# A change to a kernel

A Trainium2 kernel in raw Bass. Each change is traced through the code before it is run; then its result is given, and at the end why.

## The inputs

From the reference program:

~~~python
D_MODEL = 1024
BATCH = 1
SEQ = 256
DEPTH = 2
CTX_LEN = 256
GRID_W = 64
EPS = 1e-6
MLA_HEADS = 4
MLA_Q_RANK = 256
MLA_KV_RANK = 128
MLA_NOPE = 64
MLA_ROPE = 32
MLA_V = 64
ROPE_BASE = 10000.0
Q_BLOCK = 128
NA_HEADS = 4
NA_DIM = 64
NA_KR = 8
NA_KC = 16
ML_HEADS = 4
ML_QK = 64
ML_V = 128
ML_CHUNK = 128
N_EXPERTS = 16
D_EXPERT = 1024
EC_FACTOR = 2
MLA_W = MLA_HEADS * MLA_V
NA_W = NA_HEADS * NA_DIM
ML_W = ML_HEADS * ML_V
IN_SIZES = (MLA_Q_RANK, MLA_KV_RANK, MLA_ROPE,
            NA_W, NA_W, NA_W,
            ML_HEADS * ML_QK, ML_HEADS * ML_QK, ML_W, ML_W, 4 * ML_HEADS,
            3 * D_MODEL)
D_IN = sum(IN_SIZES)
kernel_name = 'hybrid_mla_natten_mlstm_ecmoe_diffusion'
_drawn_inputs = setup_inputs
def setup_inputs(seed: int = 0) -> dict:
    key = jax.random.key(seed)
    ks = iter(jax.random.split(key, 32))
    nrm = lambda shape, scale: jax.random.normal(next(ks), shape, jnp.float32) * scale
    L, D = DEPTH, D_MODEL
    f_bias = jnp.linspace(3.0, 6.0, ML_HEADS)
    gate_base = jnp.concatenate([jnp.zeros(ML_HEADS), f_bias, jnp.zeros(ML_HEADS), f_bias])
    return {
        'x': nrm((BATCH, SEQ, D), 1.0),
        'c': nrm((BATCH, D), 1.0),
        'ctx': nrm((BATCH, CTX_LEN, D), 1.0),
        'c_ctx': nrm((D,), 1.0),
        'w_mod': nrm((L, D, 6 * D), 0.5 * D ** -0.5),
        'b_mod': nrm((L, 6 * D), 0.02),
        'g_pre1': 1.0 + nrm((L, D), 0.02),
        'g_post1': 1.0 + nrm((L, D), 0.02),
        'g_pre2': 1.0 + nrm((L, D), 0.02),
        'g_post2': 1.0 + nrm((L, D), 0.02),
        'w_in': nrm((L, D, D_IN), D ** -0.5),
        'g_q': 1.0 + nrm((L, MLA_Q_RANK), 0.02),
        'g_kv': 1.0 + nrm((L, MLA_KV_RANK), 0.02),
        'w_uq': nrm((L, MLA_Q_RANK, MLA_HEADS, MLA_NOPE + MLA_ROPE), MLA_Q_RANK ** -0.5),
        'w_ukv': nrm((L, MLA_KV_RANK, MLA_HEADS, MLA_NOPE + MLA_V), MLA_KV_RANK ** -0.5),
        'rpb': nrm((L, NA_HEADS, 2 * NA_KR - 1, 2 * NA_KC - 1), 0.1),
        'b_ml_gates': gate_base + nrm((L, 4 * ML_HEADS), 0.1),
        'g_ml': 1.0 + nrm((L, ML_W), 0.02),
        'w_br_mla': nrm((L, MLA_W, D), MLA_W ** -0.5),
        'w_br_na': nrm((L, NA_W, D), NA_W ** -0.5),
        'w_br_ml': nrm((L, ML_W, D), ML_W ** -0.5),
        'w_out': nrm((L, D, D), D ** -0.5),
        'w_router': nrm((L, D, N_EXPERTS), D ** -0.5),
        'w_e1': nrm((L, N_EXPERTS, D, D_EXPERT), D ** -0.5),
        'w_e3': nrm((L, N_EXPERTS, D, D_EXPERT), D ** -0.5),
        'w_e2': nrm((L, N_EXPERTS, D_EXPERT, D), D_EXPERT ** -0.5),
    }
def setup_inputs(seed=0):
    import zlib
    import numpy as np
    out = dict(_drawn_inputs(seed))
    spreads = {}
    factors = {'g_post2': 3.091, 'g_q': 7.716, 'g_kv': 2.715, 'rpb': 5.281}
    for name, (base, spread) in spreads.items():
        noise = np.random.default_rng([zlib.crc32(name.encode()), seed]).standard_normal(out[name].shape)
        drawn = base * np.exp(spread * noise) if base else spread * noise
        out[name] = jnp.asarray(drawn.astype(out[name].dtype))
    for name, factor in factors.items():
        out[name] = (out[name] * factor).astype(out[name].dtype)
    return out
~~~

## The kernel

This version passes the check below. Parts that the changes do not touch are left out, as marked.

~~~python
from contextlib import ExitStack
import numpy as np
import concourse.bass as bass
from concourse import mybir
F32 = mybir.dt.float32
ALU = mybir.AluOpType
ACT = mybir.ActivationFunctionType
AX = mybir.AxisListType
P = 128
D = 1024
KD = D // P
CTX = 256
SEQ = 256
T = CTX + SEQ
EPS = 1e-6
NEG = -1e30
GRID_W = 64
HEADS = 4
# ... lines 19 to 21 left out
QK = NOPE + ROPE
NA_KR, NA_KC = 8, 16
RPB_R, RPB_C = 2 * NA_KR - 1, 2 * NA_KC - 1
ML_V = 128
# ... lines 26 to 32 stand in the diff
C_MQ, C_MK, C_MV, C_MO, C_MG, C_BG = 1184, 1440, 1696, 2208, 2720, 2736
MOD_GROUPS = [(l, g) for l in range(2) for g in range(3)]
def rope_table():
    t = np.arange(SEQ)
# ... lines 37 to 43 left out
class Layer:
    def __init__(self, n):
# ... lines 46 to 49 left out
        self.tq = slice(self.t0, T)
        self.nt = len(self.chunks)
        self.ns = len(self.streams)
        self.units = [(kind, 2 * hp + i, t) for kind in ("mla", "na") for hp in range(HEADS // 2) for t in self.chunks
# ... lines 54 to 57 left out
        self.NW = D // self.NT
UNITS0, PAIRS0 = 32, 8
LAYER0 = dict(
    params_mg=16, params=64, wgp_ready=1, wuqr_ready=1, v_ones=1, rel_loaded=16 * 2 * HEADS, rel_ready=1,
    n1_rstd=4, n1_xn=4, n1_tr=KD, n1_lat=KD, n1_ctx=KD, n2_rstd=4, router_scaled=1, shift_ready=1, xt_lo=4, xt_hi=4, xt_act=4, xt_dve=4,
    abs_f=1, log1p=1, rows_ready=1, rows_tr=1, cols_ready=1, sc_ready=HEADS, e1_ready=4 * PAIRS0,
# ... lines 64 to 70 stand in the diff
    hid_ready=N_EXP, hid_tr=N_EXP, hidT_ready=N_EXP, y_taken=N_EXP,
    scattered=32, ya_added=25, post2_squared=4,
)
def before(name, l):
    return LAYER0[name] * l
# ... lines 76 to 79 left out
def weight_loads(layer):
    loads = [("mod", *MOD_GROUPS[0], k) for k in range(KD)] if layer == 0 else []
    for c, ks in zip((C_MQ, C_MK, C_MV, C_MV + BLK, C_NQ, C_NK, C_NV), FIRST_SUMMED):
# ... lines 83 to 91 left out
    for jp in range(KD // 2):
# ... lines 93 to 102 left out
def ring_loads(layer):
    return [w for w in weight_loads(layer) if w[0] != "branch"]
# ... lines 105 to 123 left out
def pj_index(l, name):
    if l == 0 and name in ("gate_parts", "mq0"):
        return int(name == "gate_parts")
    return l * len(PROJECTIONS) + PROJECTIONS.index(name)
GROUPS = N_EXP // GROUP
EXPERT_LOADS = []
for _e in range(N_EXP + 1):
    if _e < N_EXP:
        EXPERT_LOADS += [(_e, m, q) for m in range(2) for q in range(4)]
    if _e:
        EXPERT_LOADS += [(_e - 1, 2, q) for q in range(4)]
BASE = []
_n = 0
# ... lines 137 to 146 stand in the diff
    for l in range(2):
        spare = [None] * len(ring_loads(l)) + [SPARE[l].get(j) for j in range(len(EXPERT_LOADS))]
        for name in spare:
            slot = name
            if name is None:
                slot, turn = turn % SLOTS, turn + 1
            count[slot] = count.get(slot, 0) + 1
            PREVIOUS.append(last.get(slot))
            last[slot] = len(SLOT_OF)
# ... lines 156 to 161 stand in the diff
    order = [(w, None) for w in weight_loads(l)]
    experts = [(("expert", l, *a), j) for j, a in enumerate(EXPERT_LOADS)]
    def pick(js):
        return [experts[j] for j in js]
# ... lines 166 to 175 stand in the diff
             rpb, b_ml_gates, g_ml, w_br_mla, w_br_na, w_br_ml, w_out, w_router, w_e1, w_e3, w_e2, rope, out):
    with ExitStack() as stack:
        def sb(name, *shape):
            return stack.enter_context(nc.sbuf_tensor(name, [P, *shape], F32))
        sems = {}
        def sem(name):
            if name not in sems:
                sems[name] = stack.enter_context(nc.semaphore(name))
            return sems[name]
# ... lines 185 to 190 stand in the diff
            return rows[:, 2 - 2 * l + (g - 1 if l == 0 else 2 - g), :]
        ident = sb("ident", P)
        ones = sb("ones", P)
        mixer_consts = sb("mixer_consts", 2176)
        mask_f = mixer_consts[:, 0:512]
        mask_b = mixer_consts[:, 512:1152]
        wukv = mixer_consts[:, 1152:1664].rearrange("p (a n) -> p a n", a=2)
        rope_t = mixer_consts[:, 1664:2176].rearrange("p (a n) -> p a n", a=2)
        iota = sb("iota", CAP)
        wuq = sb("wuq", 2, HEADS, QK + ROPE)
        wrt = sb("wrt", KD, 2 * N_EXP)
        sum4 = sb("sum4", ROPE)
        sum4_turned = sb("sum4_turned", ROPE)
        mgw = sb("mgw", KD, 32)
# ... lines 205 to 210 left out
        pick = sb("pick", 2, 32)
# ... lines 212 to 216 left out
        def view(at, *dims):
            n = int(np.prod(dims))
            assert at + n <= ARENA, (at, dims)
            v = arena[:, at:at + n]
            if len(dims) == 1:
                return v
            names = "abcde"[:len(dims)]
            return v.rearrange(f"p ({' '.join(names)}) -> p {' '.join(names)}",
                               **{k: d for k, d in zip(names, dims)})
        hT = view(0, KD, T)
        mT = view(4096, HEADS, T)
# ... lines 228 to 231 left out
        aT = {"mla": view(6144, 2, T), "na": view(7168, 2, T)}
# ... lines 233 to 258 left out
        early = [view(at, T) for at in (10240, 10752, 11264, 11776, 21520, 22032)]
# ... lines 260 to 263 left out
        merged = view(8192, KD, T)
        sg_m = [view(14352 + 512 * b, T) for b in range(3)]
        tmp_m = view(15888, T)
# ... lines 267 to 279 left out
        G2s = [view(8192, 2, D), view(7168, 2, D)]
        junk2 = view(18432, D)
# ... lines 282 to 288 left out
        msk = view(22912, SEQ)
        csum = view(23168, SEQ)
        pmT = view(23424, 2, 32)
        shl = view(23488, 2, N_EXP)
# ... lines 293 to 304 stand in the diff
                       "xst1": view(10240, SLOT), "merged_end": view(10240, SLOT), "gains": view(19968, SLOT)}
        def w_slot(n):
            s = SLOT_OF[n]
            return spare_slots[s] if isinstance(s, str) else ring[:, s, :]
        def landed(n):
            return sem(f"weights_landed_{SLOT_OF[n]}")
        maxima = nc.dram_tensor("maxima", [2, 2 * HEADS, T], F32)
        used = sem("weights_used")
# ... lines 313 to 315 left out
        def _(sp):
            for s, src in ((1, x), (0, ctx)):
                sp.dma_start(X[:, 2 * s:2 * s + 2, :], src.rearrange("a (c p) d -> p (a c) d", p=P)).then_inc(sem("x_loaded"), 16)
            sp.dma_start(vrow[0:8, :], c.rearrange("a (k p) -> (a k) p", p=P)).then_inc(small, 16)
            sp.dma_start(vrow[8:16, :], c_ctx.rearrange("(k p) -> k p", p=P)).then_inc(small, 16)
            sp.dma_start(vrow[16:20, :], g_q.rearrange("l (k p) -> (l k) p", p=P)).then_inc(small, 16)
            sp.dma_start(vrow[20:22, :], g_kv).then_inc(small, 16)
            sp.dma_start(vrow[22:30, :], g_ml.rearrange("l (k p) -> (l k) p", p=P)).then_inc(small, 16)
            sp.dma_start(rope_t[64:96, :, :], rope).then_inc(small, 16)
            def spare_free(l, name):
                if name[:3] == "mix" and name[3:].isdigit():
# ... lines 327 to 332 stand in the diff
                    sp.wait_ge(sem("roped"), before("roped", l) + 1)
                    sp.wait_ge(sem("proj_ready"), pj_index(l, "v3") + 1)
                elif name == "old_rows":
                    sp.wait_ge(sem("mod_tr"), 6)
                elif name == "ya0":
                    if l:
                        sp.wait_ge(sem("merged"), before("merged", l) + KD)
                    else:
                        sp.wait_ge(sem("x_post1"), 2)
                elif name in ("ya1", "gains"):
                    sp.wait_ge(sem("x_post1"), before("x_post1", l) + layers[l].nt)
                elif name == "yg":
                    sp.wait_ge(sem("n2_rstd"), before("n2_rstd", l) + layers[l].nt)
                    sp.wait_ge(sem("mod_summed"), 4)
                elif name == "xst1":
                    sp.wait_ge(sem("logit_parts"), before("logit_parts", l) + 2)
                else:
                    sp.wait_ge(sem("wo_ready"), before("wo_ready", l) + 4 * layers[l].nt)
            def load(n, dst, src):
                if isinstance(SLOT_OF[n], str):
                    spare_free(0 if n < BASE[1] else 1, SLOT_OF[n])
                elif PREVIOUS[n] is not None:
                    sp.wait_ge(used, PREVIOUS[n] + 1)
                sp.dma_start(dst, src).then_inc(landed(n), 16)
            for l in range(2):
                n_ring, n_expert = BASE[l], BASE[l] + len(ring_loads(l))
                for (kind, lw, *a), j in issue_order(l):
                    if kind == "mod4":
                        sp.wait_ge(sem("mg_branch"), 24)
                        if a[0] >= 4:
                            sp.wait_ge(sem("mod_part"), 3 * KD + a[0] - 3)
# ... lines 364 to 368 left out
                    if kind == "branch":
                        jp = a[0]
# ... lines 371 to 373 left out
                            sp.wait_ge(sem("mg_branch"), before("mg_branch", l) + 6 * (jp - 1))
                        cols = slice(jp * BLK, (jp + 1) * BLK)
# ... lines 376 to 380 left out
                    if kind == "max":
                        L, half = layers[l], a[0]
                        if half == 0:
                            sp.wait_ge(sem("rows_ready"), before("rows_ready", l) + 1)
                            for d in range(2):
                                dst = maxima[l].rearrange("(h d) t -> d h t", d=2)[d][:, L.tq]
# ... lines 387 to 409 left out
        def _(pool):
            done = [0]
            def own(ins):
                done[0] += 1
                ins.then_inc(sem("pool_own"), 1)
                pool.wait_ge(sem("pool_own"), done[0])
# ... lines 416 to 427 left out
            def mod_rows_load(o):
# ... lines 429 to 431 left out
                gains = {0: (None, g_pre1), 1: (g_post1, None), 2: (g_pre2, g_post2)}[g]
# ... lines 433 to 449 left out
            def mod_rows(o):
                mod_rows_load(o)
                mod_rows_wait()
# ... lines 453 to 501 left out
            def rope_weights(l):
# ... lines 503 to 507 left out
                pool.nop().then_inc(sem("wuqr_ready"), 1)
# ... lines 509 to 515 left out
            def rel_bias(l):
                pool.wait_ge(sem("sc_ready"), before("sc_ready", l) + HEADS)
                for r in range(2):
                    for h in range(HEADS):
                        at = ((l * HEADS + h) * RPB_R + NA_KR - 1 - 2 - r) * RPB_C + NA_KC - GRID_W
                        src = bass.AP(rpb.tensor, at, [[1, GRID_W], [RPB_C, 6], [1, GRID_W]])
                        pool.dma_start(BT[64 * r:64 * r + 64, h, :, :], src).then_inc(sem("rel_loaded"), 16)
                pool.wait_ge(sem("rel_loaded"), before("rel_loaded", l) + 16 * 2 * HEADS)
                half = NA_KC // 2
# ... lines 525 to 531 left out
                pool.nop().then_inc(sem("rel_ready"), 1)
# ... lines 533 to 540 left out
            gates_weights(0)
            v_ones(0)
            params_mla(0)
            mod_rows(1)
# ... lines 545 to 553 stand in the diff
                for s in layers[l].streams:
                    for kh in range(2):
                        ks = slice(4 * kh, 4 * kh + 4)
                        sc = modT[:, l, SC2 // 2, :, 2 * (SC2 % 2) + kh, s:s + 1]
                        sh = modT[:, l, SH2 // 2, :, 2 * (SH2 % 2) + kh, s:s + 1]
                        own(pool.tensor_tensor(wrs[:, s, ks, :], wrt[:, ks, :], sc.to_broadcast([P, 4, 2 * N_EXP]), ALU.mult))
                        own(pool.tensor_tensor(wsh[:, s, ks, :], wrt[:, ks, 0:N_EXP], sh.to_broadcast([P, 4, N_EXP]), ALU.mult))
                pool.nop().then_inc(sem("router_scaled"), 1)
            for l, L in enumerate(layers):
# ... lines 563 to 570 left out
                for g in range(GROUPS):
# ... lines 572 to 580 left out
                    pool.nop().then_inc(sem("weighted"), 1)
                    if g == 0:
                        pool.wait_ge(used, expert_load(l, 3, 0, 3) + 1 if l else expert_load(l, 2, 0, 3) + 1)
# ... lines 584 to 590 left out
        def _(pe):
            taken = [0]
            def next_slot():
                n = taken[0]
                taken[0] += 1
                pe.wait_ge(landed(n), 16 * USE[n])
                return w_slot(n)
# ... lines 598 to 608 left out
            def mods_done(l, u):
                mods = mods_summed(l, u - 2) + mods_summed(l, u - 1)
                if mods:
                    o, k = mods[-1]
                    pe.wait_ge(sem("mod_part"), KD * (o - 1) + k + 1)
                taken[0] += len(mods)
                return len(mods)
# ... lines 616 to 624 left out
            def merge_mods(l, u):
                if l == 0 and u == 7:
                    mod_turn(1)
                for o, first in SUMMED[l].items():
                    if u == first + KD:
                        mod_sum(o, mod_acc)
                    if u == first + KD + 2:
                        mod_turn(o)
            def mod_turn(o):
                l, g = MOD_GROUPS[o]
                src = mod_tmp[:, :] if g == 0 else gate_row(l, g)
# ... lines 636 to 638 left out
                for b in range(4):
                    cols = slice(128 * b, 128 * b + 128) if g == 0 else paired(b)
# ... lines 641 to 670 left out
                mm.then_inc(sem("proj_ready"), 1)
                slot_done[0] += release
            def blk(w, n=BLK):
                return w[:, 0:KD * n].rearrange("p (k n) -> p k n", k=KD)
# ... lines 675 to 680 left out
            for l, L in enumerate(layers):
                tq = L.tq
# ... lines 683 to 708 left out
                        pe.wait_ge(sem("n1_lat"), k + 1)
                        pe.wait_ge(sem("n1_ctx"), k + 1)
                        mm = pe.matmul(ps[:, PROJECTION_BANK[pj_index(0, "mq0")], :], w[:, k, 0:P], hT[:, k, :],
                                       start=k == 0, stop=k == KD - 1)
                    mm.then_inc(sem("proj_ready"), 1)
# ... lines 714 to 723 left out
                    mm.then_inc(sem("proj_ready"), 1)
# ... lines 725 to 835 left out
                    .then_inc(sem("proj_ready"), 1)
# ... lines 837 to 880 left out
                def turn(i):
                    kind, h, t = L.units[i]
                    nk_ = 4 if t >= 2 else 2
# ... lines 884 to 889 left out
                def values(i):
                    kind, h, t = L.units[i]
                    nk_ = 4 if t >= 2 else 2
# ... lines 893 to 895 left out
                        pe.wait_ge(sem("attn_o"), before("attn_o", l) + i // 2 - 1)
# ... lines 897 to 900 left out
                    mm.then_inc(sem("attn_v"), 1)
                def gate_products(n0, n1):
                    for n in range(n0, n1):
# ... lines 904 to 914 left out
                        if k == KD - 1:
                            mm.then_inc(sem("proj_ready"), 1)
                        if n % (2 * KD) == 0:
                            mm.then_inc(used, 1)
# ... lines 919 to 921 left out
                for i in range(nu + 2):
# ... lines 923 to 928 left out
                    if i < nu:
                        if i < nu // 2:
                            score(i)
                        elif i % 2 == 0:
# ... lines 933 to 935 left out
                    if 1 <= i <= nu:
                        turn(i - 1)
                    if i >= 3 and i % 2:
                        values(i - 3)
# ... lines 940 to 974 stand in the diff
                        for half in range(2):
                            g = si * 2 + half
                            if which == 1 and g >= 2:
                                pe.wait_ge(sem("g1_taken"), before("g1_taken", l) + g - 1)
                            r = 32 * ((2 if which == 2 else 0) + half) + s
                            pe.matmul(ps[:, gate_bank(which, g), :], ident[:, r:r + 1].to_broadcast([P, P]), row,
                                      start=True, stop=True).then_inc(sem(f"g{which}_ready"), 1)
                pe.wait_ge(sem("merged"), before("merged", l) + KD)
                wo = [blk(next_slot()) for nb in range(D // BLK)]
                o = 0
                for t in L.chunks:
                    for nb in range(D // BLK):
# ... lines 987 to 995 left out
                        for k in range(KD):
                            mm = pe.matmul(ps[:, o % 6, 0:BLK], merged[:, k, t * P:(t + 1) * P], wo[nb][:, k, :],
                                           start=k == 0, stop=k == KD - 1)
                            if k == 0 and t == L.chunks[-1] and nb:
                                mm.then_inc(used, 1)
# ... lines 1001 to 1008 left out
                pe.nop().then_inc(used, 1)
# ... lines 1010 to 1102 left out
                def scatter(g):
# ... lines 1104 to 1106 left out
                    for o in range(NB_):
                        si, c2, half = o // 4, (o // 2) % 2, o % 2
# ... lines 1109 to 1112 left out
                def sums_into_banks(os):
                    for o in os:
                        si, c2, half = o // 4, (o // 2) % 2, o % 2
# ... lines 1116 to 1118 left out
                def last_scatter():
                    pe.wait_ge(sem("y_taken"), before("y_taken", l) + N_EXP)
                    pe.wait_ge(sem("y_half"), l + 1)
                    for o in range(NB_):
                        si, c2, half = o // 4, (o // 2) % 2, o % 2
# ... lines 1124 to 1208 left out
        def _(act):
            done = [0]
            def own(ins):
                done[0] += 1
                ins.then_inc(sem("act_own"), 1)
                act.wait_ge(sem("act_own"), done[0])
            def copy(o, i):
                return act.activation(o, i, ACT.Copy)
# ... lines 1217 to 1221 left out
            def mod_cols(o):
                l, g = MOD_GROUPS[o]
                act.wait_ge(sem("mod_tr"), o + 1)
                src = ps[:, 7, :].rearrange("p (b j r) -> p b j r", b=4, r=32)[:, :, :, 0:2]
# ... lines 1226 to 1242 left out
                act.wait_ge(sem("proj_ready"), i + 1)
# ... lines 1244 to 1257 left out
            for l, L in enumerate(layers):
                tq, nt = L.tq, L.nt
# ... lines 1260 to 1272 left out
                            .then_inc(sem("n1_ctx"), 1)
# ... lines 1274 to 1338 left out
                for j, (name, n_) in ((1, ("ckv_sum", P)), (0, ("cq_sum", Q_RANK))):
                    b = bank(l, name)
                    cols = tq if j == 0 else slice(0, T)
# ... lines 1342 to 1361 left out
                def pt_copy(i):
                    n_ = T if L.units[i][2] >= 2 else CTX
                    act.wait_ge(sem("attn_tr"), before("attn_tr", l) + i + 1)
                    if i >= 2:
                        act.wait_ge(sem("attn_v"), before("attn_v", l) + i // 2)
                    copy(PT[i % 2][:, 0:n_], ps[:, 2 + i % 2, 0:n_]).then_inc(sem("attn_pt"), 1)
                nu = len(L.units)
                for i in range(nu + 1):
                    if i < nu:
                        n_ = T if L.units[i][2] >= 2 else CTX
# ... lines 1372 to 1376 left out
                    if i >= 1:
                        pt_copy(i - 1)
                    for f in range(6):
                        if i < nu and gate_step(f, nu) == i:
# ... lines 1381 to 1393 stand in the diff
                        mod_cols(5 if l else 2)
                exp_ln()
                def gate_rows_taken(which, G):
                    for si, s in enumerate(L.streams):
                        for half in range(2):
                            act.wait_ge(sem(f"g{which}_ready"), before(f"g{which}_ready", l) + 2 * si + half + 1)
                            copy(G[:, s, 512 * half:512 * half + 512], ps[:, gate_bank(which, 2 * si + half), :]).then_inc(sem(f"g{which}_taken"), 1)
                def post_stat(which, t, y, junk):
                    own(act.activation(junk, y, ACT.Square, accum_out=stat[:, 40 + t:41 + t]))
                    rstd(stat[:, 40 + t:41 + t], stat[:, 40 + t:41 + t], D).then_inc(sem(f"post{which}_rstd"), 1)
                o = 0
                for j, t in enumerate(L.chunks):
# ... lines 1406 to 1419 left out
                    rstd(stat[:, 40 + t:41 + t], stat[:, 40 + t:41 + t], D).then_inc(sem("post1_rstd"), 1)
# ... lines 1421 to 1424 left out
                def parts_taken(js, n):
                    cols = slice(L.chunks[js[0]] * P, (L.chunks[js[-1]] + 1) * P)
                    act.wait_ge(sem("logit_parts"), before("logit_parts", l) + n)
                    copy(lgT[:, cols], ps[:, parts_bank(L, js[-1]), cols]).then_inc(sem("lgT_ready"), 1)
# ... lines 1429 to 1520 left out
        def _(dve):
            done = [0]
            def own(ins):
                done[0] += 1
                ins.then_inc(sem("dve_own"), 1)
                dve.wait_ge(sem("dve_own"), done[0])
            def mod_row(o):
                l, g = MOD_GROUPS[o]
                dst = mod_tmp[:, :] if g == 0 else gate_row(l, g)
# ... lines 1530 to 1554 left out
            def mod4_part(k):
# ... lines 1556 to 1559 left out
                for j in range(4):
                    cols = slice(512 * j, 512 * j + 512)
# ... lines 1562 to 1582 left out
            for l, L in enumerate(layers):
                tq, nt = L.tq, L.nt
# ... lines 1585 to 1596 left out
                            .then_inc(sem("n1_lat"), 1)
# ... lines 1598 to 1613 left out
                for d in range(2):
                    rows = slice(32 * d, 32 * d + 32)
# ... lines 1616 to 1723 left out
                dve.wait_ge(sem("proj_taken"), pj_index(l, "q3") + 1)
# ... lines 1725 to 1727 left out
                dve.tensor_tensor(ql, ql, qrt[64:96, :, :], ALU.add).then_inc(sem("roped"), 1)
# ... lines 1729 to 1747 left out
                def head(i):
                    kind, h, t = L.units[i]
                    dve.wait_ge(sem("attn_v"), before("attn_v", l) + i // 2 + 1)
                    to, o = aT[kind][:, h // 2, t * P:(t + 1) * P], ps[:, 4 + i // 2 % 2, 0:P]
                    if kind == "na":
                        to, o = turned_rows(to), o.rearrange("p (r c) -> p r c", c=GRID_W)
                    dve.tensor_copy(to, o).then_inc(sem("attn_o"), 1)
                nu = len(L.units)
                for i in range(nu + 3):
                    if 1 <= i <= nu:
                        normalise(i - 1)
                    if i < nu // 2:
                        row_max(i)
                    elif i < nu and i % 2 == 0:
                        row_max(i)
# ... lines 1763 to 1780 stand in the diff
                        else:
# ... lines 1782 to 1789 stand in the diff
                    s = t // 2
                    if t % 2 == 0:
                        dve.wait_ge(sem(f"g{which}_taken"), before(f"g{which}_taken", l) + 2 * L.streams.index(s) + 2)
                    dve.wait_ge(sem(f"post{which}_rstd"), before(f"post{which}_rstd", l) + j + 1)
                    own(dve.scalar_tensor_tensor(out=tmp, in0=Y[:, t, :], scalar=stat[:, 40 + t:41 + t], in1=G[:, s, :],
                                                 op0=ALU.mult, op1=ALU.mult))
                    dve.tensor_tensor(X[:, t, :], X[:, t, :], tmp, ALU.add).then_inc(sem(f"x_post{which}"), 1)
# ... lines 1797 to 1802 left out
                def post1(j, t):
                    s = t // 2
                    if t % 2 == 0:
                        dve.wait_ge(sem("g1_taken"), before("g1_taken", l) + 2 * L.streams.index(s) + 2)
                    for nb in range(4):
                        o = 4 * j + nb
                        cols = slice(nb * BLK, (nb + 1) * BLK)
                        dve.wait_ge(sem("wo_squared"), before("wo_squared", l) + o + 1)
                        if nb == 3 and j == nt - 1:
                            dve.wait_ge(sem("shift_ready"), l + 1)
                            dve.tensor_reduce(shl[:, 0:ns, :], ps[:, 6, 0:P * ns].rearrange("p (s k e) -> p s e k", s=ns, k=KD),
                                              AX.X, ALU.add).then_inc(sem("shift_taken"), 1)
# ... lines 1815 to 1817 left out
                        dve.tensor_tensor(Ym[:, t, cols], ps[:, o % 6, 0:BLK], G1[:, s, cols], ALU.mult).then_inc(sem("wo_taken"), 1)
# ... lines 1819 to 1822 left out
                    if j == nt - 1:
                        dve.scalar_tensor_tensor(out=X[:, t, 0:512], in0=Ym[:, t, 0:512], scalar=stat[:, 40 + t:41 + t],
                                                 in1=X[:, t, 0:512], op0=ALU.mult, op1=ALU.add).then_inc(sem("x_half"), 1)
# ... lines 1826 to 1899 left out
                def scatter_add(g):
                    for o in range(NB_):
                        si, c2, half = o // 4, (o // 2) % 2, o % 2
# ... lines 1903 to 1966 left out
def final_bank(L, o):
    si, c2, half = o // 4, (o // 2) % 2, o % 2
# ... lines 1969 to 1971 left out
def gather_pieces(L, g):
    order = [(b, si) for b in range(2) for si in range(L.ns)] if g == 0 else [(b, si) for si in reversed(range(L.ns)) for b in range(2)]
# ... lines 1974 to 2017 left out
~~~

## The check

Each version is built for the chip and then run in the instruction-level simulator with its race detector on. The run must end, and the outputs must be finite and agree with the reference within bounds. A version can fail by a data race, a semaphore race, a deadlock, NaN or inf, wrong values, a read of memory that it has not written, or a refusal by the build. The simulator fills memory that was never written with NaN and refuses most reads of bytes that still belong to an earlier tile.

## Change 1, to the kernel above

~~~diff
--- before.py
+++ after.py
@@ -26,7 +26,7 @@
 N_EXP = 16
 CAP = 32
 GROUP = P // CAP
-SLOTS = 8
+SLOTS = 7
 SLOT = 2048
 BLK = SLOT // KD
 C_CQ, C_CKV, C_NQ, C_NK, C_NV = 0, 256, 416, 672, 928
@@ -64,7 +64,7 @@
     exp_done=4 * PAIRS0, p_ready=PAIRS0, num_ready=2 * PAIRS0, num_used=2 * PAIRS0, head_rstd=1, hn_ready=1,
     hm_tr=HEADS, mlstm_out=HEADS, hm_taken=HEADS, lowrank_ready=1, roped=1,
     attn_score=UNITS0, attn_max=UNITS0, attn_exp=UNITS0, attn_p=UNITS0, attn_tr=UNITS0, attn_pt=UNITS0,
-    attn_v=UNITS0 // 2, attn_o=UNITS0 // 2, mg_gate=18, mg_sig=24, mg_branch=24, mg_used=24, merged=KD,
+    attn_v=UNITS0 // 2, attn_o=UNITS0 // 2, mg_gate=0, mg_sig=24, mg_branch=24, mg_used=24, merged=KD,
     wo_ready=16, wo_squared=16, wo_taken=16, post1_summed=4, g1_ready=4, g1_taken=4, g2_ready=4, g2_taken=4, post1_rstd=4, post2_rstd=4,
     x_post1=4, x_post2=4, logit_parts=2, lgT_ready=2, logits=2, logits_used=4, lg_shift=1, lg_exp=1, aff_ready=1, affT_tr=1, rank_ready=1, rank_tr=1,
     hot_ready=16, rows_scaled=16, weighted=4, gathered=16, gt_tr=4, gt_ready=4, xs_lat=8, xs_ctx=8, silu=N_EXP,
@@ -137,10 +137,10 @@
 for _l in range(2):
     BASE.append(_n)
     _n += len(ring_loads(_l)) + len(EXPERT_LOADS)
-SPARE = [{2: "mix0", 5: "mix1", 8: "mix2", 11: "mix3", 14: "yg", 17: "xst1", 20: "ya0", 23: "ya1"},
+SPARE = [{2: "mix0", 5: "mix1", 8: "mix2", 11: "mix3", 14: "yg", 17: "xst1", 20: "ya0", 23: "ya1", 26: "held"},
          {2: "ctx_rows", 5: "mixer_consts", 8: "old_rows", 11: "ya0", 14: "mix0", 17: "yg", 20: "mix1", 23: "mix2",
-          26: "mix3", 29: "merged_end", 32: "ya1", 35: "gains"}]
-SPARE_ORDER = [[2, 5, 8, 11, 20], [23, 14, 17], [2, 5, 8, 11], [14, 20, 23, 26], [29, 32, 17, 35]]
+          26: "mix3", 29: "merged_end", 32: "ya1", 35: "gains", 38: "held"}]
+SPARE_ORDER = [[26, 2, 5, 8, 11, 20], [23, 14, 17], [2, 5, 38, 8, 11], [14, 20, 23, 26], [29, 32, 17, 35]]
 SLOT_OF, PREVIOUS, USE = [], [], []
 def _assign_slots():
     turn, last, count = 0, {}, {f"mix{i}": 2 for i in range(4)}
@@ -156,6 +156,13 @@
             SLOT_OF.append(slot)
             USE.append(count[slot])
 _assign_slots()
+PRODUCTS = ("P1", "P2", "P5", "P6", "P3", "P4", "P7")
+def gate_block(n):
+    return BASE[0] + ring_loads(0).index(("in", 0, C_BG + n % 3 * D + (n // 3 + 1) * BLK, BLK))
+def product_banks(n):
+    return n % 2, 2, 5
+def branch_bank(l, u):
+    return 3 + (u % 3 if l else u % 2)
 def max_load(layer, u):
     return BASE[layer] + ring_loads(layer).index(("max", layer, u // 4))
 def issue_order(l):
@@ -166,10 +173,10 @@
     ring = [e for e in experts if e[1] not in SPARE[l]]
     if l == 0:
         mods = [(("mod4", l, k), None) for k in range(KD)]
-        order += mods[:4] + ring[:4] + mods[4:] + pick(SPARE_ORDER[0]) + ring[4:8] + pick(SPARE_ORDER[1]) + ring[8:]
+        order += mods[:4] + ring[:3] + mods[4:] + pick(SPARE_ORDER[0]) + ring[3:7] + pick(SPARE_ORDER[1]) + ring[7:]
         return order
-    return order[:-4] + pick(SPARE_ORDER[2][:2]) + order[-4:] + pick(SPARE_ORDER[2][2:]) + ring[:4] + pick(SPARE_ORDER[3]) + \
-        ring[4:8] + pick(SPARE_ORDER[4]) + ring[8:]
+    return order[:-4] + pick(SPARE_ORDER[2][:3]) + order[-4:] + pick(SPARE_ORDER[2][3:]) + ring[:3] + pick(SPARE_ORDER[3]) + \
+        ring[3:7] + pick(SPARE_ORDER[4]) + ring[7:]
 def expert_load(l, e, m, q):
     return BASE[l] + len(ring_loads(l)) + EXPERT_LOADS.index((e, m, q))
 def backbone(nc, x, c, ctx, c_ctx, w_mod, b_mod, g_pre1, g_post1, g_pre2, g_post2, w_in, g_q, g_kv, w_uq, w_ukv,
@@ -185,6 +192,7 @@
         layers = [Layer(0), Layer(1)]
         X = sb("X", 4, D)
         ring = sb("ring", SLOTS, SLOT)
+        held = sb("held", SLOT)
         rows = sb("rows", 7, 512)
         mod_tmp, b_row, g_row = (rows[:, i, :] for i in (4, 5, 6))
         def gate_row(l, g):
@@ -293,12 +301,21 @@
         wuq_flat = wuq.rearrange("p k h e -> p (k h e)")
         wrs = wuq_flat[:, 0:512].rearrange("p (s k e) -> p s k e", s=2, k=KD)
         wsh = wuq_flat[:, 512:768].rearrange("p (s k e) -> p s k e", s=2, k=KD)
+        A11, A12, A21, A22 = (hT[:, 4 * kh:4 * kh + 4, CTX * th:CTX * th + CTX] for th in range(2) for kh in range(2))
+        S1, S2, S3 = (v.rearrange("p (k t) -> p k t", k=4) for v in (held[:, 0:1024], held[:, 1024:2048], wuq_flat))
+        S4 = A21
+        T1, T2, T4 = (v.rearrange("p (k n) -> p k n", k=4)
+                      for v in (mixer_consts[:, 1152:1664], view(23040, 512), rows[:, 4, :]))
+        sg_w = [view(14352 + 512 * b, T) for b in range(4)]
+        def quarters(w):
+            v = w.rearrange("p (k n) -> p k n", k=KD)
+            return [v[:, 4 * kh:4 * kh + 4, P * fh:P * fh + P] for kh in range(2) for fh in range(2)]
         ps = stack.enter_context(nc.psum_tensor("ps", [P, 8, 512], F32))
         COL_C, COL_GQ, COL_GKV, COL_GML = 0, 16, 20, 22
         def mod_col(l, vec, k, s):
             return modT[:, l, vec // 2, k % 4, 2 * (vec % 2) + k // 4, s:s + 1]
         SH1, SC1, GT1, SH2, SC2, GT2 = range(6)
-        spare_slots = {**{f"mix{i}": view(SLOT * i, SLOT) for i in range(4)},
+        spare_slots = {"held": held[:, :], **{f"mix{i}": view(SLOT * i, SLOT) for i in range(4)},
                        "ctx_rows": X[:, 0:2, :].rearrange("p a d -> p (a d)"), "mixer_consts": mixer_consts[:, 0:SLOT],
                        "old_rows": rows[:, 2:6, :].rearrange("p a n -> p (a n)"),
                        "ya0": view(14336, SLOT), "ya1": view(16384, SLOT), "yg": view(12288, SLOT),
@@ -327,6 +344,11 @@
                     sp.wait_ge(sem("mg_branch"), before("mg_branch", l) + 24)
                     if l == 0:
                         sp.wait_ge(sem("mod_part"), 3 * KD + 4 + int(name[3:]) + 1)
+                elif name == "held":
+                    if l:
+                        sp.wait_ge(used, expert_load(0, *EXPERT_LOADS[26]) + 1)
+                    else:
+                        sp.wait_ge(sem("mg_branch"), 24)
                 elif name == "ctx_rows":
                     sp.wait_ge(sem("h1_tr"), 2 * 2)
                 elif name == "mixer_consts":
@@ -545,9 +567,44 @@
             rope_weights(0)
             router_load(0)
             rel_bias(0)
-            for o in range(2, 5):
-                mod_rows(o)
+            mod_rows(2)
+            def subtract(o, a, b):
+                return pool.tensor_tensor(o, a, b, ALU.subtract)
+            def token_sums():
+                pool.wait_ge(sem("n1_lat"), KD)
+                pool.wait_ge(sem("n1_ctx"), KD)
+                own(pool.tensor_tensor(S1, A21, A22, ALU.add))
+                own(subtract(S2, S1, A11))
+                pool.wait_ge(sem("proj_ready"), pj_index(0, "q3") + 1)
+                own(subtract(S3, A11, A21))
+                pool.wait_ge(sem("proj_ready"), pj_index(0, "gate5") + 1)
+                own(subtract(S4, A12, S2))
+                pool.nop().then_inc(sem("token_sums"), 1)
+            def weight_sums(n):
+                load = gate_block(n)
+                B11, B12, B21, B22 = quarters(w_slot(load))
+                pool.wait_ge(landed(load), 16 * USE[load])
+                if n:
+                    pool.wait_ge(sem("products"), 7 * (n - 1) + 1 + PRODUCTS.index("P5"))
+                subtract(T1, B12, B11).then_inc(sem("weight_sums"), 1)
+                pool.wait_ge(sem("weight_sums"), 4 * n + 1)
+                if n:
+                    pool.wait_ge(sem("products"), 7 * (n - 1) + 1 + PRODUCTS.index("P6"))
+                subtract(T2, B22, T1).then_inc(sem("weight_sums"), 1)
+                pool.wait_ge(sem("weight_sums"), 4 * n + 2)
+                if n:
+                    pool.wait_ge(sem("products"), 7 * (n - 1) + 1 + PRODUCTS.index("P4"))
+                subtract(T4, B21, T2).then_inc(sem("weight_sums"), 1)
+                subtract(B12, B22, B12).then_inc(sem("weight_sums"), 1)
+            token_sums()
+            pool.wait_ge(sem("attn_v"), UNITS0 // 2)
+            for n in range(9):
+                weight_sums(n)
+                if n == 6:
+                    mod_rows(3)
+            mod_rows(4)
             def router_weights(l):
+                pool.wait_ge(sem("mg_branch"), before("mg_branch", l) + 24)
                 pool.wait_ge(sem("router_loaded"), 64 * (l + 1))
                 pool.wait_ge(sem("mod_col"), 6 if l else 3)
                 pool.wait_ge(sem("proj_ready"), pj_index(l, "q3") + 1)
@@ -940,35 +997,76 @@
                 pe.wait_ge(sem("attn_o"), before("attn_o", l) + nu // 2)
                 pe.wait_ge(sem("proj_taken"), pj[0])
                 pe.nop().then_inc(used, 1)
-                u = 0
+                def branch_product(u, wb):
+                    jp, m, half = u // 6, u // 2 % 3, u % 2
+                    cols = slice(half * P, (half + 1) * P)
+                    k0, src = ((0, aT["mla"]), (2, aT["na"]), (4, mT))[m]
+                    nk_ = 4 if m == 2 else 2
+                    freed = 0
+                    back = 3 if l else 2
+                    if u >= back:
+                        pe.wait_ge(sem("mg_used"), before("mg_used", l) + u - back + 1)
+                    for k in range(nk_):
+                        if k == nk_ - 2 and half:
+                            freed = (1 if jp else 0) + mods_done(l, u)
+                        mm = pe.matmul(ps[:, branch_bank(l, u), tq], wb[:, k0 + k, cols], src[:, k, tq],
+                                       start=k == 0, stop=k == nk_ - 1)
+                        if freed and k == nk_ - 2:
+                            mm.then_inc(used, freed)
+                    mm.then_inc(sem("mg_branch"), 1)
+                    merge_mods(l, u)
+                def seven_products(n, u, w, wb):
+                    assert taken[0] - 1 == gate_block(n)
+                    B11, T3, B21, B22 = quarters(w)
+                    A, B, C = (ps[:, b, 0:256] for b in product_banks(n))
+                    def product(o, wt, at, start):
+                        for k in range(4):
+                            mm = pe.matmul(o, wt[:, k, :], at[:, k, :], start=start and k == 0, stop=k == 3, skip_group_check=True)
+                        mm.then_inc(sem("products"), 1)
+                    if n == 0:
+                        pe.wait_ge(sem("token_sums"), 1)
+                    if n >= 2:
+                        pe.wait_ge(sem("gate_added"), 4 * (n - 1))
+                    product(A, B11, A11, True)
+                    if n:
+                        pe.wait_ge(sem("part_copied"), 4 * n)
+                    product(B, B21, A12, True)
+                    pe.wait_ge(sem("weight_sums"), 4 * n + 1)
+                    if n:
+                        pe.wait_ge(sem("gate_added"), 4 * (n - 1) + 2)
+                    product(C, T1, S1, True)
+                    pe.wait_ge(sem("weight_sums"), 4 * n + 2)
+                    pe.wait_ge(sem("part_copied"), 4 * n + 1)
+                    product(A, T2, S2, False)
+                    pe.wait_ge(sem("part_copied"), 4 * n + 2)
+                    product(C, B22, S4, False)
+                    branch_product(u, wb)
+                    pe.wait_ge(sem("weight_sums"), 4 * n + 3)
+                    pe.wait_ge(sem("gate_added"), 4 * n + 1)
+                    product(B, T4, A22, True)
+                    pe.wait_ge(sem("weight_sums"), 4 * n + 4)
+                    pe.wait_ge(sem("part_copied"), 4 * n + 3)
+                    product(A, T3, S3, False)
+                    branch_product(u + 1, wb)
                 for jp in range(KD // 2):
                     wb = branches[jp % 2]
                     pe.wait_ge(sem(f"branch_landed_{jp % 2}"), 48 * (2 * l + jp // 2 + 1))
                     for m in range(3):
+                        u = 6 * jp + 2 * m
                         if jp:
-                            wg = blk(next_slot())
+                            wg = next_slot()
+                        if jp and l == 0:
+                            seven_products(u // 2 - 3, u, wg, wb)
+                            continue
                         for half in range(2):
-                            if u >= 3:
-                                pe.wait_ge(sem("mg_used"), before("mg_used", l) + u - 2)
-                            cols = slice(half * P, (half + 1) * P)
                             if jp:
+                                if u + half >= 3:
+                                    pe.wait_ge(sem("mg_used"), before("mg_used", l) + u + half - 2)
                                 for k in range(KD):
-                                    mm = pe.matmul(ps[:, u % 3, tq], wg[:, k, cols], hT[:, k, tq],
+                                    mm = pe.matmul(ps[:, (u + half) % 3, tq], blk(wg)[:, k, half * P:(half + 1) * P], hT[:, k, tq],
                                                    start=k == 0, stop=k == KD - 1)
                                 mm.then_inc(sem("mg_gate"), 1)
-                            k0, src = ((0, aT["mla"]), (2, aT["na"]), (4, mT))[m]
-                            nk_ = 4 if m == 2 else 2
-                            freed = 0
-                            for k in range(nk_):
-                                if k == nk_ - 2 and half:
-                                    freed = (1 if jp else 0) + mods_done(l, u)
-                                mm = pe.matmul(ps[:, 3 + u % 3, tq], wb[:, k0 + k, cols], src[:, k, tq],
-                                               start=k == 0, stop=k == nk_ - 1)
-                                if freed and k == nk_ - 2:
-                                    mm.then_inc(used, freed)
-                            mm.then_inc(sem("mg_branch"), 1)
-                            merge_mods(l, u)
-                            u += 1
+                            branch_product(u + half, wb)
                 def spread_gate(which):
                     row = gate_row(l, which)
                     for si, s in enumerate(L.streams):
@@ -1381,13 +1479,35 @@
                             took_plain(early[f][:, tq], bank(l, f"gate{f}")[:, tq])
                 act.wait_ge(sem("attn_o"), before("attn_o", l) + nu // 2)
                 act.wait_ge(sem("proj_taken"), pj[0])
+                def part_copies(n, u):
+                    A, B, C = (ps[:, b, 0:256] for b in product_banks(n))
+                    for i, (name, src, dst) in enumerate((("P1", A, sg_w[u % 4][:, 0:256]),
+                                                          ("P5", C, sg_w[(u + 1) % 4][:, 256:512]),
+                                                          ("P6", A, sg_w[(u + 1) % 4][:, 0:256]),
+                                                          ("P4", B, sg_w[u % 4][:, 256:512]))):
+                        if i < 2:
+                            act.wait_ge(sem("mg_used"), u - 2 + i)
+                        act.wait_ge(sem("products"), 7 * n + 1 + PRODUCTS.index(name))
+                        copy(dst, src).then_inc(sem("part_copied"), 1)
                 for u in range(24):
-                    if u >= 3:
-                        act.wait_ge(sem("mg_used"), before("mg_used", l) + u - 2)
-                    if u >= 6:
-                        act.wait_ge(sem("mg_gate"), before("mg_gate", l) + u - 5)
-                    src = early[u] if u < 6 else ps[:, u % 3, :]
-                    act.activation(sg_m[u % 3][:, tq], src[:, tq], ACT.Sigmoid).then_inc(sem("mg_sig"), 1)
+                    if l:
+                        if u >= 3:
+                            act.wait_ge(sem("mg_used"), before("mg_used", l) + u - 2)
+                        if u >= 6:
+                            act.wait_ge(sem("mg_gate"), before("mg_gate", l) + u - 5)
+                        src = early[u] if u < 6 else ps[:, u % 3, :]
+                        dst = sg_m[u % 3]
+                    elif u < 6:
+                        if u >= 4:
+                            act.wait_ge(sem("mg_used"), u - 2)
+                        src, dst = early[u], sg_w[u % 4]
+                    else:
+                        n = (u - 6) // 2
+                        if u % 2 == 0:
+                            part_copies(n, u)
+                            act.wait_ge(sem("gate_added"), 4 * n + 4)
+                        src = dst = sg_w[u % 4]
+                    act.activation(dst[:, tq], src[:, tq], ACT.Sigmoid).then_inc(sem("mg_sig"), 1)
                     if l == 0 and u == 8:
                         mod_cols(1)
                     if u == 17:
@@ -1763,18 +1883,38 @@
                         row_max(i + 1)
                     if i >= 4 and i % 2 == 0:
                         head(i - 4)
-                for u in range(24):
+                def gate_add(o, a, b):
+                    dve.tensor_tensor(o, a, b, ALU.add).then_inc(sem("gate_added"), 1)
+                def gate_sums_early(n, u):
+                    A, B, C = (ps[:, b, 0:256] for b in product_banks(n))
+                    s0, s1 = sg_w[u % 4], sg_w[(u + 1) % 4]
+                    dve.wait_ge(sem("part_copied"), 4 * n + 1)
+                    dve.wait_ge(sem("products"), 7 * n + 1 + PRODUCTS.index("P2"))
+                    gate_add(s0[:, 0:256], B, s0[:, 0:256])
+                def gate_sums(n, u):
+                    A, B, C = (ps[:, b, 0:256] for b in product_banks(n))
+                    s0, s1 = sg_w[u % 4], sg_w[(u + 1) % 4]
+                    dve.wait_ge(sem("part_copied"), 4 * n + 3)
+                    dve.wait_ge(sem("products"), 7 * n + 1 + PRODUCTS.index("P3"))
+                    gate_add(s1[:, 0:256], C, s1[:, 0:256])
+                    dve.wait_ge(sem("products"), 7 * n + 1 + PRODUCTS.index("P7"))
+                    gate_add(s1[:, 256:512], A, s1[:, 256:512])
+                    dve.wait_ge(sem("part_copied"), 4 * n + 4)
+                    gate_add(s0[:, 256:512], A, s0[:, 256:512])
+                def gated(u):
                     jp, m, half = u // 6, (u // 2) % 3, u % 2
                     dst = merged[:, 2 * jp + half, tq]
+                    sg = sg_m[u % 3] if l else sg_w[u % 4]
+                    prod = tmp_m if l else sg
                     dve.wait_ge(sem("mg_sig"), before("mg_sig", l) + u + 1)
                     dve.wait_ge(sem("mg_branch"), before("mg_branch", l) + u + 1)
+                    branch = ps[:, branch_bank(l, u), tq]
                     if m == 0:
-                        dve.tensor_tensor(dst, sg_m[u % 3][:, tq], ps[:, 3 + u % 3, tq], ALU.mult).then_inc(sem("mg_used"), 1)
+                        dve.tensor_tensor(dst, sg[:, tq], branch, ALU.mult).then_inc(sem("mg_used"), 1)
                     else:
-                        dve.tensor_tensor(tmp_m[:, tq], sg_m[u % 3][:, tq], ps[:, 3 + u % 3, tq], ALU.mult)\
-                            .then_inc(sem("mg_used"), 1)
+                        dve.tensor_tensor(prod[:, tq], sg[:, tq], branch, ALU.mult).then_inc(sem("mg_used"), 1)
                         dve.wait_ge(sem("mg_used"), before("mg_used", l) + u + 1)
-                        ins = dve.tensor_tensor(dst, dst, tmp_m[:, tq], ALU.add)
+                        ins = dve.tensor_tensor(dst, dst, prod[:, tq], ALU.add)
                         if m == 2:
                             ins.then_inc(sem("merged"), 1)
                             dve.wait_ge(sem("merged"), before("merged", l) + 2 * jp + half + 1)
@@ -1782,8 +1922,22 @@
                             own(ins)
                     if u == 15:
                         mod_row(5 if l else 2)
+                def mods(u):
                     for o, k in mods_summed(l, u):
                         mod_part(o, k)
+                for u in range(0, 24, 2):
+                    if l or u < 6:
+                        for v in (u, u + 1):
+                            gated(v)
+                            mods(v)
+                        continue
+                    n = (u - 6) // 2
+                    gate_sums_early(n, u)
+                    mods(u)
+                    gate_sums(n, u)
+                    gated(u)
+                    gated(u + 1)
+                    mods(u + 1)
                 if l == 0:
                     mod_row(3)
                 def post(which, j, t, Y, G, tmp):
~~~

### Trace

1. Hunks in order.
- `SLOTS` 8 to 7: ring one slot smaller.
- `mg_gate` layer-0 count 18 to 0.
- `SPARE`/`SPARE_ORDER`: expert loads 26 (l=0) and 38 (l=1) go to new slot "held".
- New `PRODUCTS`, `gate_block`, `product_banks` (n%2, 2, 5), `branch_bank` (3+u%2 in layer 0).
- `issue_order`: ring slices 4/8 become 3/7.
- `held` allocated.
- Views A11..A22 of `hT`, S1/S2 in `held`, S3 in `wuq_flat`, S4=A21, T1/T2/T4, `sg_w` with four buffers.
- `spare_free("held")`.
- Pool: `token_sums`, `weight_sums`, moved `mod_rows(3)`, `(4)`; a wait in `router_weights`.
- PE: `branch_product`, `seven_products`.
- ACT: `part_copies`, in-place sigmoid.
- DVE: `gate_sums_early`, `gate_sums`, `gated`, `mods`.

2. Space and shapes. The ring loses 8 KiB, `held` adds 8 KiB. `sg_w[3]` = 14352+1536 = 15888, which is `tmp_m`, unused in layer 0 now. `wuq` holds 2·4·(96+32) = 1024 elements, so S3 is [4,256], matching A11. T1, T2, T4 are 512 elements, [4,128], matching a quarter. Pool operands are SBUF only; each `gate_add` has one PSUM input. All legal.

3. Algebra. With a11,a12,a21,a22 = (kh0,th0),(kh1,th0),(kh0,th1),(kh1,th1) and b = (kh,fh): `s0[0:256]` = P1+P2 = C11. Bank A becomes P1+P6 = U2, copied to `s1[0:256]`; bank C becomes P5+P3; their sum is C12 (th0, fh1). A+P7 = U3; `s1[256:512]` = P5+U3 = C22. `s0[256:512]` = P4+U3 with T4 = B21−T2, the sign-flipped form, giving C21. The placement is right.

4. Written-bits. `product(A, T2, S2, False)` adds onto P1, whose `start=True` set the bits in bank n%2; no other start touches that bank between. Bank 5 behaves likewise, since branch products use banks 3 and 4. `P4` restarts bank 2 with `start=True`. Accumulation holds.

5. PSUM ordering, n=0 (u=6).
- P1 copy waits `products`≥1; P6 waits `part_copied`≥1.
- P5 copy waits `products`≥3; P3 waits `part_copied`≥2.
- P6 copy waits ≥4; P7 waits `part_copied`≥3.
- DVE reads B after `products`≥2; P4 waits `gate_added`≥1.
- DVE reads C at ≥5, A at ≥7, after ACT's copies 2 and 3. ACT's P4 copy of B comes after DVE's B read through P4.
- n=1: P2 waits `part_copied`≥4, P5 waits `gate_added`≥2; n=2: P1 on bank 0 waits `gate_added`≥4; n=8 waits 28, 32, 30.
For n=0 banks 0, 2, 5 were attention and projection banks, closed by `attn_o` and `proj_taken` before the loop. No bank is shared unordered.

6. Branch banks. `branch_product(6)` waits `mg_used`≥5, so gated(4) has read bank 3; u=7 waits ≥6, gated(5), bank 4. u=23 waits ≥22, gated(21). Does this cycle? PE at u=8 needs gated(6), which needs `mg_sig`≥7, which needs `gate_added`≥4, fed by products 1..7, already issued. No cycle.

7. Does ACT overwrite `sg_w` while DVE still uses it? `mg_used` is incremented by the multiply; for m≠0 the following add reads `prod`, which is now `sg` itself. ACT writing `sg_w[u%4]` must follow the add of gated(u−4). P1 copy waits `mg_used`≥u−2, the multiply of gated(u−3). Before that multiply DVE ran `own(ins)` or the `merged` wait of gated(u−4), so the add was complete. For u=6: ≥4 is gated(3)'s multiply; the previous user is gated(2), m=1, closed by `own`. P5 copy into `sg_w[(u+1)%4]` waits ≥u−1: for u=6, ≥5 is gated(4)'s multiply, after gated(3)'s `own`. For u=10: previous users 6, 7 have m=0, waits 8 and 9 cover counts 7 and 8. For u=4,5 the wait `u - 2` gives 2, 3 against users 0, 1. Can gated(u−2) run before the P5 copy? It belongs to block n−1, needing only that block's work. Closed.

8. In-place sigmoid. For even u it waits `gate_added`≥4n+4, so all adds and, through `part_copied`≥4n+4, all copies are complete; the odd sigmoid follows that wait on the same queue. Same-engine pairs on DVE: the four adds write disjoint quarters. gated(u) reads after `mg_sig`. Ordered.

9. Pool sums. S1→S2 by `own`. T1→T2→T4 by the `weight_sums` waits. The last `subtract(B12, B22, B12)` overwrites B12, read by T1, complete at wait 4n+1. It has no wait after T4, but T4 reads B21, T2 and writes T4: disjoint. Counts 4n+3 and 4n+4: PE treats ≥4n+3 as T4 done. The Trainium skill, GPSIMD Engine Reference, gives per-core FIFO and completion once all eight cores finish; each core finishes T4's share first, so T4 completes first. Next trip: T1 waits P5 of n−1 (7(n−1)+3), T2 P6, T4 P4, the readers. The slot release in `branch_product(u+1)` follows P7, which waited 4n+4. Closed.

10. Aliases in `token_sums`. S3 overwrites `wuq` after "q3". S4 overwrites `hT` (A21) after `proj_ready` reaches "gate5"; S1 and S3 read A21 earlier, with `own`. Whether gate5 is the last projection in PE order depends on `PROJECTIONS`, left out. T1 overwrites `wukv` after `attn_v`≥16. `router_weights` writes `wrs` over S3 only after `mg_branch`≥24, after the last P7. `held` load in layer 0 waits the same count; in layer 1 it waits `used` past load 26.

11. T4 is `rows[:,4]` = `mod_tmp`. DVE's `mod_row` writes `mod_tmp` only for g==0: group 3, called after the u loop, after gated(23) waited `mg_branch`≥24, past the last P4. Group 0 came at the start. `mod_turn(1)` at u=7 reads `gate_row(0,1)`, row 2. `mod_rows(3)` uses `b_row`/`g_row` presumably; most of the body of `mod_rows_load` is left out. It sits after `weight_sums(6)` (u=18), later than `mod_row(2)` at u=15, and `weight_sums(7)` follows it; `mod_row(3)` needs it only after the loop. T2 at 23040..23552 overlaps `msk`, `csum`, `pmT`, `shl`, used after the merge; other views nearby are left out.

12. Ring with seven slots. Loads wait `used`≥PREVIOUS+1 by the computed chain. Consumption order of experts: ring[:3], ring[3:7] take slots freed in turn; the four `wo` slots plus three fill seven, which explains ring[:3]. Spare loads issued ahead wait on merge or post1 events, not on experts. Layer 1's "held" load, issued before the last four weight loads, waits on a layer-0 release long past. `pick` sets cover all keys: 9 in layer 0, 13 in layer 1 (5+4+4). Pool's `landed(load)` wait uses the same `USE` as PE. The layer-0 mod loads interleaved in the ring with the merge's gate blocks are summed by `mods(u)`, whose tables are left out.

13. Counts. `mg_gate` is not incremented in layer 0, so `before`=0 is right; `mg_sig`, `mg_used`, `mg_branch` stay 24. `mods_done` at odd u waits for mods of u−2, u−1: `mods(u−1)` runs after `gate_sums_early`, needing P2 and ScalarE's P1 copy, before `branch_product(u)`. That placement avoids a cycle.

14. Weighing. No printed line shows a race, cycle or illegal operand; fp32 Winograd adds only small rounding. The riskiest new access is ACT's copy into `sg_w` against DVE's add reading `prod`, closed by `act.wait_ge(sem("mg_used"), u - 2 + i)` with DVE's `own(ins)`. Residual risk lies in left-out alias lines and the seven-slot ring. The forecast is a pass.

Verdict before the run: it passes the check (chance of passing: 66 in 100).

### Result

The version passed the check. It also gave the right result on a Trainium2 chip.

## Why change 1 passed

A near version failed with a data race:

~~~text
PsumBankConflict: PSUM bank conflict (core 0): Activation READ(ps) and the earlier PE WRITE(ps) both use PSUM bank 0, partitions 0-31, and nothing orders them: the earlier instruction is PE instruction #745 and engine Activation is only synchronized with PE instructions through #741.
Prior Instruction I-2564 :  PE Matmult out=[dt.float32@ps_set+256:[[4096, 128], [1, 256]]] in=[dt.float32@arena_set+3584:[[23568, 128], [1, 256]], dt.float32@ring_set+9984:[[14336, 128], [1, 128]]] start_tensor_calc=False stop_tensor_calc=True tile_size=(128, 128) tile_position=(0, 0)  update:S[products]++1
[cut]
~~~

From that version to this one (the hunks that bear on the fault; one other is left out):

~~~diff
--- before.py
+++ after.py
@@ -161,5 +161,5 @@
     return BASE[0] + ring_loads(0).index(("in", 0, C_BG + n % 3 * D + (n // 3 + 1) * BLK, BLK))
 def product_banks(n):
-    return (0, 1) if n % 2 == 0 else (2, 5)
+    return n % 2, 2, 5
 def branch_bank(l, u):
     return 3 + (u % 3 if l else u % 2)
@@ -1019,6 +1019,5 @@
                     assert taken[0] - 1 == gate_block(n)
                     B11, T3, B21, B22 = quarters(w)
-                    x, y = product_banks(n)
-                    A, B, C, D_ = (ps[:, x, 0:256], ps[:, x, 256:512], ps[:, y, 0:256], ps[:, y, 256:512])
+                    A, B, C = (ps[:, b, 0:256] for b in product_banks(n))
                     def product(o, wt, at, start):
                         for k in range(4):
@@ -1030,6 +1029,10 @@
                         pe.wait_ge(sem("gate_added"), 4 * (n - 1))
                     product(A, B11, A11, True)
+                    if n:
+                        pe.wait_ge(sem("part_copied"), 4 * n)
                     product(B, B21, A12, True)
                     pe.wait_ge(sem("weight_sums"), 4 * n + 1)
+                    if n:
+                        pe.wait_ge(sem("gate_added"), 4 * (n - 1) + 2)
                     product(C, T1, S1, True)
                     pe.wait_ge(sem("weight_sums"), 4 * n + 2)
@@ -1040,5 +1043,6 @@
                     branch_product(u, wb)
                     pe.wait_ge(sem("weight_sums"), 4 * n + 3)
-                    product(D_, T4, A22, True)
+                    pe.wait_ge(sem("gate_added"), 4 * n + 1)
+                    product(B, T4, A22, True)
                     pe.wait_ge(sem("weight_sums"), 4 * n + 4)
                     pe.wait_ge(sem("part_copied"), 4 * n + 3)
@@ -1477,9 +1481,9 @@
                 act.wait_ge(sem("proj_taken"), pj[0])
                 def part_copies(n, u):
-                    x, y = product_banks(n)
-                    for i, (name, src, dst) in enumerate((("P1", ps[:, x, 0:256], sg_w[u % 4][:, 0:256]),
-                                                          ("P5", ps[:, y, 0:256], sg_w[(u + 1) % 4][:, 256:512]),
-                                                          ("P6", ps[:, x, 0:256], sg_w[(u + 1) % 4][:, 0:256]),
-                                                          ("P4", ps[:, y, 256:512], sg_w[u % 4][:, 256:512]))):
+                    A, B, C = (ps[:, b, 0:256] for b in product_banks(n))
+                    for i, (name, src, dst) in enumerate((("P1", A, sg_w[u % 4][:, 0:256]),
+                                                          ("P5", C, sg_w[(u + 1) % 4][:, 256:512]),
+                                                          ("P6", A, sg_w[(u + 1) % 4][:, 0:256]),
+                                                          ("P4", B, sg_w[u % 4][:, 256:512]))):
                         if i < 2:
                             act.wait_ge(sem("mg_used"), u - 2 + i)
~~~

The change could most easily have broken where ScalarE and VectorE read partial gate products out of PSUM while TensorE goes on with the next product. The deciding rule comes from the Trainium skill, PSUM — Partial Sum Buffer: two engines must be kept apart per bank and quadrant, even on disjoint columns.

The near version put `A` and `B` in the two halves of bank `x`, which is 0 for even n. Of `products`, ScalarE's P1 copy waits only for ≥ 7n+1, and `product(B, B21, A12, True)` followed P1 with no wait. The message shows a matmul into `ps_set+256` with `start_tensor_calc=False` and `products`++1, which is the last of P2's four matmuls. ScalarE is synchronized through #741, and #745 lies four instructions later. No other matmul stands between P1 and P2 there, so #741 is P1's last matmul, which is the point that the P1 copy out of bank 0 waits for.

Here `return n % 2, 2, 5` gives `A`, `B` and `C` separate banks, and reuse is ordered by waits:
- P2 waits `part_copied` ≥ `4 * n`, ScalarE's P4 copy out of bank 2.
- P4 waits `gate_added` ≥ `4 * n + 1`, VectorE's read of `B`.
- P5 waits `4 * (n - 1) + 2`, VectorE's read of `C`.

The check passed, and the chip run also gave the right result.

The trace in hindsight. One sentence of step 12 is false: not all spare loads wait on merge or post1 events, since `spare_free` makes "yg" wait on `n2_rstd` and `mod_summed`, "xst1" on `logit_parts`, "ctx_rows" on `h1_tr`, "mixer_consts" on `roped` and `proj_ready`, and "old_rows" on `mod_tr`. This did not affect the result. Step 5 decided it: it ordered every bank read against the next product and quoted the waits 28, 32, 30 for n=8, which recount correctly. Step 14 named the `sg_w` copy as the riskiest access; the near version's run points instead at the bank separation of step 5.

Several steps rested on left-out lines:
- Step 5: earlier use of banks 0, 2, 5.
- Step 10: the order of `PROJECTIONS`.
- Step 11: most of the body of `mod_rows_load`, guessed with "presumably", and the views near 23040.
- Step 12: the mod tables.

The pass, with the right result on the chip, settles those alias and seven-slot ring doubts for these inputs.

To carry over. When a change leaves several matmul results in PSUM for ScalarE or VectorE to read while TensorE continues, list the bank of each result and check that every read is ordered by a semaphore against every TensorE write to that bank and quadrant; disjoint column halves of one bank do not separate them.
